# A change to a kernel

A Trainium2 kernel in raw Bass. Each change is traced through the code before it is run; then its result is given, and at the end why.

## The inputs

From the reference program:

~~~python
D_MODEL = 1024
BATCH = 1
SEQ = 256
DEPTH = 2
N_META = 16
BLOCK = 128
META_PAD = BLOCK - N_META
RMS_EPS = 1e-6
NEG_INF = -1e30
LRU_WIDTH = D_MODEL // 2
LRU_HEADS = 8
LRU_BLOCK_W = LRU_WIDTH // LRU_HEADS
CONV_W = 4
LRU_C = 8.0
ATT_HEADS = 8
ATT_KV_HEADS = 2
ATT_HEAD_DIM = 64
WINDOW = 128
ROPE_THETA = 500000.0
ROT_DIM = ATT_HEAD_DIM // 4
Q_WIDTH = ATT_HEADS * ATT_HEAD_DIM
KV_WIDTH = ATT_KV_HEADS * ATT_HEAD_DIM
AB_IN_WIDTH = 2 * LRU_WIDTH + Q_WIDTH + 2 * KV_WIDTH
AB_OUT_WIDTH = LRU_WIDTH + Q_WIDTH
SPLIT_AB = (LRU_WIDTH, 2 * LRU_WIDTH, 2 * LRU_WIDTH + Q_WIDTH, 2 * LRU_WIDTH + Q_WIDTH + KV_WIDTH)
RET_HEADS = 4
RET_QK_DIM = D_MODEL // RET_HEADS
RET_V_DIM = 2 * D_MODEL // RET_HEADS
RET_THETA = 10000.0
RET_IN_WIDTH = 6 * D_MODEL
SPLIT_RET = (D_MODEL, 2 * D_MODEL, 4 * D_MODEL)
D_FF = -(-8 * D_MODEL // (3 * 256)) * 256
F32 = jnp.float32
HEAD_DIM = 64
ROT_DIM_2 = HEAD_DIM // 4
DIFF_HEADS = 4
DIFF_VDIM = 2 * HEAD_DIM
SB_HEADS = 8
def setup_inputs(seed=0):
    out = dict(first_inputs(seed))
    for name, value in second_inputs(seed + 1).items():
        if name != "x":
            out[name + "_2"] = value
    return out
def setup_inputs(seed=0):
    import zlib
    import numpy as np
    out = dict(_drawn_inputs(seed))
    spreads = {}
    factors = {'mix_norm_ab': 2.922,
     'lru_b_a': 27.203,
     'lru_b_i': 8.0,
     'q_norm': 8.0,
     'k_norm': 8.0,
     'attn_sinks': 200.0,
     'lam_q1_2': 2.756,
     'diff_norm_g_2': 65.484,
     'g_ffn1_pre_2': 17.481,
     'g_ffn1_post_2': 109.022,
     'g_mix_post_2': 60.013,
     'g_ffn2_pre_2': 18.774,
     'g_ffn2_post_2': 139.637,
     'mix_norm_ret': 26.409,
     'ffn_norm': 5.404,
     'w_moba_o_2': 3.43,
     'g_mix_pre_2': 3.689}
    for name, (base, spread) in spreads.items():
        noise = np.random.default_rng([zlib.crc32(name.encode()), seed]).standard_normal(out[name].shape)
        drawn = base * np.exp(spread * noise) if base else spread * noise
        out[name] = __import__('jax').numpy.asarray(drawn.astype(out[name].dtype))
    for name, factor in factors.items():
        out[name] = (out[name] * factor).astype(out[name].dtype)
    return out
~~~

## The kernel

This version passes the check below. Parts that the changes do not touch are left out, as marked.

~~~python
import math
from contextlib import ExitStack
import numpy as np
import concourse.bass as bass
from concourse import mybir
F32 = mybir.dt.float32
F32R = mybir.dt.float32r
ALU = mybir.AluOpType
ACT = mybir.ActivationFunctionType
AX = mybir.AxisListType
P = 128
D = 1024
KT = D // P
META = 16
# ... lines 15 to 17 left out
FF = 2816
# ... lines 19 to 21 left out
NDN = FF // 256
SLOTS = 4
AHEAD = 2
CH = 2048
EPS = 1e-6
NEG = -1e30
LAYERS = 2
ROT = 16
TOK = [(0, META), (META, META + P), (META + P, T1)]
C_ID, C_TRI, C_ONE, C_PERM, C_NEGC, C_NEGT = (i * P for i in range(6))
# ... lines 32 to 43 left out
NA = 66
G2 = NA
# ... lines 46 to 62 left out
    half = ROT // 2
# ... lines 64 to 70 left out
    for tb in range(2):
# ... lines 72 to 93 left out
PLAN = [("in0", 7), ("out0", 4), ("gu0", NGU), ("dn0", NDN), ("in1", 24), ("out1", 8), ("gu1", NGU), ("dn1", NDN)]
# ... lines 95 to 97 left out
BASE, _n = {}, 0
for _name, _c in PLAN:
    BASE[_name] = _n
# ... lines 101 to 107 left out
POST_END = [BASE[_n] + dict(PLAN)[_n] for _n in ("dn2", "wout0", "dn3", "dn4", "wout1", "dn5")]
EVB = {"in1": 0}
def build_program(nc, a):
    es = ExitStack()
    with es:
# ... lines 113 to 123 left out
        hT, _ = new("hT", [P, KT, T1])
        xn_hi, xn_at = new("xn_hi", [P, KT * T1], F32R)
        xn_lo, _ = new("xn_lo", [P, KT * T1], F32R)
# ... lines 127 to 135 left out
        misc, _ = new("misc", [P, 16])
        tokc, _ = new("tokc", [P, 16])
# ... lines 138 to 150 left out
        gs, ysb, junk, sq4 = layer_map(y_at, [("gs", [P, 2, 2, 512]), ("ysb", [P, 2, D]), ("junk", [P, D]),
                                             ("sq4", [P, 2, D])], y_end)
        x_nat, va, vb = layer_map(y_at, [("x_nat", [P, 3, D]), ("va", [P, P]), ("vb", [P, P])], y_end)
        out_sb, = layer_map(y_at, [("out_sb", [P, 2, D])], y_end)
        y0, e0, pt0, pts0, lru_w, c0, xsq, lamv, lamc = layer_map(y_at, [("y0", [P, 10, T1]), ("e0", [P, 8, 432]), ("pt0", [P, 4, 384]),
                                                           ("pts0", [P, T1]), ("lru_w", [P, 8, P]), ("c0", [P, M_W]), ("xsq", [P, D]), ("lamv", [P, 4, 2 * 64]), ("lamc", [P, 8])], y_end)
# ... lines 157 to 170 left out
        e2_at = y_at + 4 * (2048 + 2 * D + D + 2 * D)
        gt, = layer_map(y_at, [("gt", [P, 3, 2, D])], e2_at)
# ... lines 173 to 176 left out
        rcol, scol = tokc[:, 0:2], tokc[:, 2:4]
        rcol8 = tokc[:, 10:12]
        ssq, ystd, yrstd = tokc[:, 4:6], tokc[:, 6:8], tokc[:, 8:10]
        ps = es.enter_context(nc.psum_tensor("banks", [P, 8 * 512], F32))
        def bank(b, n=1):
            return ps[:, b * 512:(b + n) * 512].rearrange("p (b c) -> p b c", c=512)
        ident, tri, ones = cst[:, C_ID:C_ID + P], cst[:, C_TRI:C_TRI + P], cst[:, C_ONE:C_ONE + P]
        perm, negc, negt = cst[:, C_PERM:C_PERM + P], cst[:, C_NEGC:C_NEGC + P], cst[:, C_NEGT:C_NEGT + P]
        ident_r, negc_r, negt_r, band_r = (mask_r[:, n, :] for n in range(4))
        sgn = cst[:, C_SGN:C_SGN + 384]
        eps_c, zero_c, one_c, qg8 = misc[:, 0:1], misc[:, 1:2], misc[:, 2:3], misc[:, 3:4]
        nlam = [misc[:, 4 + l:5 + l] for l in range(2)]
        sinks = misc[:, 8:16]
        S = {}
        def sem(name):
            S[name] = es.enter_context(nc.semaphore(name))
        for name in """in_x in_va in_vb memd xsd dgr rbc rcp0 ed ea hrs kd0 ptd pta yrnh raw_q raw_r raw_h w_h0 w_l0 lru_s in_cst in_lru in_ret out_dram raw0 raw1 raw2 raw3 w_hi w_lo pe_chunk pe_tile h_ready stat std rstd
            xh xl g1 silu silur act ah al evac hsq hacc
# ... lines 195 to 201 stand in the diff
        def chain(e, name):
            count = counts.setdefault(name, [0])
            def link(ins):
                count[0] += 1
                ins.then_inc(S[name], 1)
                e.wait_ge(S[name], count[0])
            return link
        counts = {}
        def sweep(e, base, start, peel, loops, tail, body):
            for k in range(start, start + peel):
                body(base + k, 0, k)
# ... lines 213 to 219 left out
        def load(e, n0, i, src, shape):
            if n0 >= SLOTS:
                e.wait_ge(S["pe_chunk"], n0 - SLOTS + 1 + 4 * i)
# ... lines 223 to 225 left out
        def split_hi(n0, i):
# ... lines 227 to 231 left out
            nc.scalar.activation(w_hi[:, n0 % SLOTS, :], raw[:, n0 % SLOTS, :], ACT.Copy).then_inc(S["w_hi"], 1)
# ... lines 233 to 244 left out
        def pe_narrow(e, n0, i, k0, t, first=None, halves=(0, 1)):
            e.wait_ge(S["w_lo"], n0 + 1 + 4 * i)
            pairs = [(m, kt) for m in halves for kt in range(KT)]
            if first is not None:
                pairs = [(m, kt) for kt in range(KT) for m in halves]
            for m, kt in pairs:
                if first is not None and m == 0:
                    e.wait_ge(S[first[0]], first[1] + kt + 1)
                last = product(e, 2 * (k0 % 2) + m, n0 % SLOTS, kt * 256 + m * P, xn_hi[:, kt * t:(kt + 1) * t],
                               xn_lo[:, kt * t:(kt + 1) * t], t, kt == 0, kt == KT - 1)
            if 1 in halves:
                last.then_inc(S["pe_chunk"], 1)
        def pe_wide(e, n0, k, chunks, xh, xl, t, xt0=0, i=0, ready=None, free=None, order=range(8)):
            e.wait_ge(S["w_lo"], n0 + 1 + 4 * i)
            for m in order:
                if k == 0 and free:
                    free(m)
                for j in range(2):
# ... lines 263 to 270 left out
                    last = product(e, m, n0 % SLOTS, j * D + m * P, o, l, t, k == 0 and j == 0,
# ... lines 272 to 274 left out
            last.then_inc(S["pe_chunk"], 1)
        def wait_tile(e, w, m):
# ... lines 277 to 279 left out
            else:
                e.wait_ge(S["pe_chunk"], BASE[name] + dict(PLAN)[name])
        pe, act, dve, pool, sp = nc.tensor, nc.scalar, nc.vector, nc.gpsimd, nc.sync
# ... lines 283 to 288 left out
        def hv(kt, off, t):
            return hT[:, kt, off:off + t]
        def pool_sumsq(s, pi, t):
            for kt in range(KT):
# ... lines 293 to 297 left out
                else:
                    pool.wait_ge(S["hacc"], 8 * (pi - 1) + kt)
                    pool.tensor_tensor(sacc[:, 0:t], sacc[:, 0:t], hsq[:, kt % 2, 0:t], ALU.add).then_inc(S["hacc"], 1)
# ... lines 301 to 303 left out
        def act_std(s, t):
            act.wait_ge(S["stat"], s + 1)
            act.activation(std[:, 0:t], ps[:, 7 * 512:7 * 512 + t], ACT.Sqrt, bias=eps_c, scale=1.0 / D).then_inc(S["std"], 1)
        def dve_rstd(s, t):
            dve.wait_ge(S["std"], s + 1)
            dve.reciprocal(rstd[:, 0:t], std[:, 0:t]).then_inc(S["rstd"], 1)
            dve.wait_ge(S["rstd"], s + 1)
        def act_fill(pi, g0, base, off, t):
            for kt in range(KT):
                act.wait_ge(S["h_ready"], 8 * pi + kt + 1)
                if kt == 6:
                    act.wait_ge(S["pe_chunk"], base)
                act.activation(xn_hi[:, kt * t:(kt + 1) * t], hv(kt, off, t), ACT.Copy,
                               scale=gcol[:, g0 + kt:g0 + kt + 1]).then_inc(S["xh"], 1)
                if pi > 1 or kt >= 2:
                    act.wait_ge(S["hacc"], 8 * (pi - 1) + kt - 1)
                act.activation(hsq[:, kt % 2, 0:t], hv(kt, off, t), ACT.Square).then_inc(S["hsq"], 1)
# ... lines 321 to 325 left out
        def dve_residual(w, fill=None, off=0, t=T1):
            for m in range(KT):
                wait_tile(dve, w, m)
                dve.tensor_tensor(hv(m, off, t), hv(m, off, t), ps[:, m * 512:m * 512 + t], ALU.add).then_inc(S["h_ready"], 1)
# ... lines 330 to 333 left out
        def ring(f, u):
            return 2 * ((RING0[f] + u) % 3)
        def down_banks(f):
            a0, a1 = ring(f, 8), ring(f, 9)
            return a0, a0 + 1, a1, a1 + 1
        def turn_banks(f):
            return ring(f, 10), ring(f, 10) + 1, 6, 7
        def tok(x, kt, tb):
            return x[:, kt * T2 + tb * P:kt * T2 + tb * P + P]
        def hcol(kt, tb):
            return hT[:, kt, META + tb * P:META + tb * P + P]
# ... lines 345 to 358 left out
        def pe_turn(j, tb, b):
            for half, done in enumerate(("yva", "yvd")):
                pe.wait_ge(S[done], 2 * j + tb + 1)
                for n in range(4):
                    at = (b + half) * 512 + n * P
                    c = (4 * half + n) * P
                    ins = pe.transpose(ps[:, at:at + P], ysb[:, tb, c:c + P], ident)
                ins.then_inc(S["yT"], 1)
        def pe_xffn(f, j):
            fi, base, dn = f - 2, BASE[f"gu{f}"], BASE[f"dn{f}"]
            def quarter(n0, u, q, tb, fill):
                b, slot = ring(f, u) + tb, n0 % SLOTS
                pe.wait_ge(S["w_lo"], n0 + 1)
                for i in range(4):
# ... lines 373 to 375 left out
                    w = slice(i * 512, (i + 1) * 512)
                    last = token_product(b, tok(xn_hi, kt, tb), tok(xn_lo, kt, tb), [w_hi[:, slot, w]], [w_lo[:, slot, w]],
                                         kt == 0, kt == KT - 1)
                return last
            def turn(g):
                for tb in range(2):
                    pe.wait_ge(S["gact"], 12 * fi + 2 * g + tb + 1)
                    if g:
                        pe.wait_ge(S["fl"], 12 * fi + 2 * (g - 1) + tb + 1)
                    for n in range(2 if g == NGRP - 1 else 4):
                        at = (6 + tb) * 512 + n * P
                        ins = pe.transpose(ps[:, at:at + P], gs[:, g % 2, tb, n * P:(n + 1) * P], ident)
# ... lines 388 to 391 left out
            if f > 2:
                pe_turn(j, 1, 6)
# ... lines 394 to 396 left out
            for q in range(2):
                quarter(base + q, 0, q, 1, True).then_inc(S["pe_chunk"], 1)
            for u in range(1, 11):
                for q in range(2):
                    for tb in range(2):
                        if q == 0 and u >= 3:
                            pe.wait_ge(S["gact" if (u - 3) % 2 else "gsil"], 12 * fi + 2 * ((u - 3) // 2) + tb + 1)
# ... lines 404 to 406 left out
                        if tb:
                            last.then_inc(S["pe_chunk"], 1)
# ... lines 409 to 421 left out
            a0, _, a1, _ = down_banks(f)
            def down(k, j2, tb):
                kt, slot = 2 * k + j2, (dn + k) % SLOTS
                w = [slice(j2 * D + h * 512, j2 * D + (h + 1) * 512) for h in range(2)]
                return token_product((a0, a1)[tb], tok(act_hi, kt, tb), tok(act_lo, kt, tb), [w_hi[:, slot, x] for x in w],
                                     [w_lo[:, slot, x] for x in w], kt == 0, kt == NFF - 1)
            for k in range(NDN - 2):
                pe.wait_ge(S["w_lo"], dn + k + 1)
                pe.wait_ge(S["fl"], 12 * fi + 2 * (k // 2) + 2)
                for j2 in range(2):
                    for tb in range(2):
                        if k == 0 and j2 == 0:
                            pe.wait_ge(S["gact" if tb else "gsil"], 12 * fi + 10)
                        last = down(k, j2, tb)
# ... lines 436 to 441 stand in the diff
                pe.wait_ge(S["fl"], 12 * fi + 12)
                for j2 in range(2):
                    last = down(k, j2, 0)
            last.then_inc(S["ymm"], 1)
# ... lines 446 to 452 stand in the diff
            fi, base = f - 2, BASE[f"gu{f}"]
            def silu(g):
                u = 2 * g
                c = 512 if g < NGRP - 1 else 256
                for tb in range(2):
                    if tb:
                        act.wait_ge(S["pe_chunk"], base + 2 * u + 2)
                    else:
                        act.wait_ge(S["gmm"], 11 * fi + u + 1)
                    if g >= 2:
                        act.wait_ge(S["gT"], 12 * fi + 2 * (g - 2) + tb + 1)
                    b = (ring(f, u) + tb) * 512
                    act.activation(gs[:, g % 2, tb, 0:c], ps[:, b:b + c], ACT.Silu, scale=rcol[:, tb:tb + 1]).then_inc(S["gsil"], 1)
            def hidden_hi(g):
                n = 4 if g < NGRP - 1 else 2
                for tb in range(2):
                    act.wait_ge(S["gT"], 12 * fi + 2 * g + tb + 1)
                    b = (6 + tb) * 512
                    act.activation(hidden(act_hi, g, tb, n), ps[:, b:b + n * P].rearrange("p (n t) -> p n t", t=P),
                                   ACT.Copy).then_inc(S["fh"], 1)
            for c in range(2 * 11 + NDN):
                if c or f == 2:
                    split_hi(base + c + AHEAD, 0)
                if c == 4:
                    act.wait_ge(S["stat"], s + 1)
                    act.activation(scol, ps[:, 7 * 512:7 * 512 + 4].rearrange("p (n two) -> p n two", two=2)[:, :, 0], ACT.Sqrt,
                                   bias=eps_c, scale=1.0 / D).then_inc(S["std"], 1)
                    act.wait_ge(S["rstd"], s + 1)
                    silu(0)
                elif c in (6, 10, 14, 18, 22):
                    silu((c - 2) // 4)
                if c in (9, 13, 17, 21, 23, 24):
# ... lines 485 to 490 stand in the diff
            fi, base = f - 2, BASE[f"gu{f}"]
            def gated(g):
                u = 2 * g + 1 if g < NGRP - 1 else 2 * g
                c, at = (512, 0) if g < NGRP - 1 else (256, 256)
                for tb in range(2):
                    if tb:
                        dve.wait_ge(S["pe_chunk"], base + 2 * u + 2)
                    else:
                        dve.wait_ge(S["gmm"], 11 * fi + u + 1)
                    dve.wait_ge(S["gsil"], 12 * fi + 2 * g + tb + 1)
                    b = (ring(f, u) + tb) * 512 + at
# ... lines 502 to 504 left out
            def hidden_lo(g):
                n = 4 if g < NGRP - 1 else 2
                for tb in range(2):
                    dve.wait_ge(S["fh"], 12 * fi + 2 * g + tb + 1)
                    b = (6 + tb) * 512
                    dve.tensor_tensor(hidden(act_lo, g, tb, n), ps[:, b:b + n * P].rearrange("p (n t) -> p n t", t=P),
                                      hidden(act_hi, g, tb, n).bitcast(F32), ALU.subtract).then_inc(S["fl"], 1)
            for c in range(2 * 11 + NDN):
                if c or f == 2:
                    split_lo(base + c + AHEAD, 0)
                if c == 4:
                    dve.wait_ge(S["std"], s + 1)
                    dve.reciprocal(rcol, scol).then_inc(S["rstd"], 1)
# ... lines 518 to 522 left out
        def act_post(j, banks, g0, ahead=None):
            def scale(tb):
                a = banks[tb] * 512
                act.wait_ge(S["ymm"] if tb == 0 else S["pe_chunk"], j + 1 if tb == 0 else POST_END[j])
                act.activation(junk[:, :], ps[:, a:a + 1024], ACT.Square, accum_out=ssq[:, tb:tb + 1]).then_inc(S["ysq"], 1)
                act.wait_ge(S["ysq"], 2 * j + tb + 1)
                act.activation(ystd[:, tb:tb + 1], ssq[:, tb:tb + 1], ACT.Sqrt, bias=eps_c, scale=1.0 / D).then_inc(S["yst"], 1)
            def leave(tb):
                a = banks[tb] * 512
                act.wait_ge(S["yrs"], 2 * j + tb + 1)
                act.activation(ysb[:, tb, 0:512], ps[:, a:a + 512], ACT.Copy, scale=yrstd[:, tb:tb + 1]).then_inc(S["yva"], 1)
            def fill_hi(kt, tb):
                if g0 is None:
                    return
                act.wait_ge(S["h2"], 16 * j + 8 * tb + kt + 1)
                act.activation(tok(xn_hi, kt, tb), hcol(kt, tb), ACT.Copy, scale=gcol[:, g0 + kt:g0 + kt + 1]).then_inc(S["x2h"], 1)
            scale(0)
            leave(0)
            for kt in range(4):
                fill_hi(kt, 0)
            scale(1)
            fill_hi(4, 0)
            leave(1)
            for kt in range(5, KT):
                fill_hi(kt, 0)
            if ahead:
                split_hi(ahead, 0)
            for kt in range(KT):
                fill_hi(kt, 1)
            if g0 is not None:
                for tb in range(2):
                    for half in range(2):
                        act.activation(sq4[:, tb, half * 512:(half + 1) * 512].rearrange("p (n t) -> p n t", t=P),
                                       hT[:, 4 * half:4 * half + 4, META + tb * P:META + tb * P + P], ACT.Square).then_inc(S["sq2"], 1)
        def dve_post(j, banks, turned, gy, g0, ahead=None):
            def leave(tb):
                a = banks[tb] * 512
                dve.wait_ge(S["ymm"] if tb == 0 else S["pe_chunk"], j + 1 if tb == 0 else POST_END[j])
                dve.wait_ge(S["yst"], 2 * j + tb + 1)
                dve.reciprocal(yrstd[:, tb:tb + 1], ystd[:, tb:tb + 1]).then_inc(S["yrs"], 1)
                dve.wait_ge(S["yrs"], 2 * j + tb + 1)
                dve.tensor_scalar(ysb[:, tb, 512:1024], ps[:, a:a + 512], yrstd[:, tb:tb + 1], None, ALU.mult).then_inc(S["yvd"], 1)
            def add(kt, tb):
                dve.wait_ge(S["yT"], 4 * j + 2 * tb + kt // 4 + 1)
                b = turned[2 * tb + kt // 4] * 512 + (kt % 4) * P
                dve.scalar_tensor_tensor(out=hcol(kt, tb), in0=ps[:, b:b + P], scalar=gcol[:, gy + kt:gy + kt + 1], in1=hcol(kt, tb),
                                         op0=ALU.mult, op1=ALU.add).then_inc(S["h2"], 1)
            def fill_lo(kt, tb):
                if g0 is None:
                    return
                dve.wait_ge(S["x2h"], 16 * j + 8 * tb + kt + 1)
                dve.scalar_tensor_tensor(out=tok(xn_lo, kt, tb), in0=hcol(kt, tb), scalar=gcol[:, g0 + kt:g0 + kt + 1],
                                         in1=tok(xn_hi, kt, tb).bitcast(F32), op0=ALU.mult, op1=ALU.subtract).then_inc(S["x2l"], 1)
            leave(0)
            for kt in range(KT):
                add(kt, 0)
                if kt:
                    fill_lo(kt - 1, 0)
                if kt == 4:
                    leave(1)
            fill_lo(KT - 1, 0)
            if ahead:
                split_lo(ahead, 0)
            for kt in range(KT):
                add(kt, 1)
# ... lines 588 to 593 stand in the diff
            pool.tensor_tensor(sq4[:, :, 0:512], sq4[:, :, 0:512], sq4[:, :, 512:1024], ALU.add).then_inc(S["sa2"], 1)
            pool.wait_ge(S["sa2"], 3 * j + 1)
            pool.tensor_tensor(sq4[:, :, 0:256], sq4[:, :, 0:256], sq4[:, :, 256:512], ALU.add).then_inc(S["sa2"], 1)
            pool.wait_ge(S["sa2"], 3 * j + 2)
            pool.wait_ge(S["stat"], s)
            pool.tensor_tensor(sacc[:, 0:T2].rearrange("p (n t) -> p n t", t=P), sq4[:, :, 0:128], sq4[:, :, 128:256],
                               ALU.add).then_inc(S["sa2"], 1)
        def sp_xffn(f, w_gate, w_up, w_dn):
            gv = w_gate.rearrange("(k p) c -> p k c", p=P)
            uv = w_up.rearrange("(k p) c -> p k c", p=P)
            base = BASE[f"gu{f}"]
            for c in range(20):
                g, q = c // 4, c % 2
                v = uv if c % 4 >= 2 else gv
                load(sp, base + c, 0, v[:, 4 * q:4 * q + 4, 512 * g:512 * g + 512], (4, 512))
            for q in range(2):
                n0 = base + 20 + q
                sp.wait_ge(S["pe_chunk"], n0 - SLOTS + 1)
                both = raw[:, n0 % SLOTS, :].rearrange("p (k c) -> p k c", c=512)
                sp.dma_start(both[:, :, 0:256], gv[:, 4 * q:4 * q + 4, 2560:2816]).then_inc(raw_in[n0 % SLOTS], 16)
                sp.dma_start(both[:, :, 256:512], uv[:, 4 * q:4 * q + 4, 2560:2816]).then_inc(S[f"raw_up{q}"], 16)
            sp_wide(BASE[f"dn{f}"], w_dn.rearrange("(k p) c -> p k c", p=P), NDN, 0, 0)
        def pe_ffn(f, s, pi, x, t):
# ... lines 617 to 624 left out
            def down(n0, i, k0):
# ... lines 626 to 631 left out
                pe_wide(pe, n0, k0, NDN, act_hi, act_lo, t, i=i, ready=ready, free=free,
                        order=[4, 5, 6, 7, 0, 1, 2, 3] if k0 == 0 else range(8))
            sweep(pe, dn, 0, 1, 2, 2, down)
        def dve_ffn(f, s, t):
            rs = rstd[:, 0:t]
            def gu(n0, i, k0):
                if k0 < 2:
                    split_lo(n0 + AHEAD, i)
# ... lines 640 to 643 left out
                if k0 % 2 == 0:
                    if c >= 2:
                        dve.wait_ge(S["al"], NPAIR * f + c - 1 + 2 * i)
                    dve.wait_ge(S["pe_chunk"], n0 + 1 + 4 * i)
                    dve.tensor_tensor(g, bank(0, 2)[:, :, 0:t], rep(rs, 2, t), ALU.mult).then_inc(S["g1"], 1)
                else:
                    dve.wait_ge(S["pe_chunk"], n0 + 1 + 4 * i)
                    dve.wait_ge(S["silur"], NPAIR * f + c + 1 + 2 * i)
                    dve.tensor_tensor(g, g, bank(2, 2)[:, :, 0:t], ALU.mult).then_inc(S["act"], 1)
                if k0 >= 2:
                    split_lo(n0 + AHEAD, i)
            sweep(dve, BASE[f"gu{f}"], 0, 2, 5, 0, gu)
            sweep(dve, BASE[f"dn{f}"], 0, 1, 2, 2, lambda n0, i, k0: split_lo(n0 + AHEAD, i))
        def act_ffn(f, s, t):
            def gu(n0, i, k0):
                split_hi(n0 + AHEAD, i)
# ... lines 660 to 666 left out
                else:
# ... lines 668 to 670 left out
                    act.activation(dst, g, ACT.Copy).then_inc(S["ah"], 1)
            sweep(act, BASE[f"gu{f}"], 0, 2, 5, 0, gu)
            sweep(act, BASE[f"dn{f}"], 0, 1, 2, 2, lambda n0, i, k0: split_hi(n0 + AHEAD, i))
# ... lines 674 to 719 left out
        def sp_in0(k):
            n0 = BASE["in0"] + k
            if n0 >= SLOTS:
                sp.wait_ge(S["pe_chunk"], n0 - SLOTS + 1)
            dst = raw[:, n0 % SLOTS, :].rearrange("p (k c) -> p k c", c=256)
            if k in (3, 5):
                v = a["ab_w_in"][0].rearrange("(k p) c -> p k c", p=P)
                for n in range(4):
                    m, kv = n // 2, n % 2
                    c = 1024 + 256 * kv + 64 * (k - 3) + 64 * m
                    sp.dma_start(dst[:, :, 64 * n:64 * n + 64], v[:, :, c:c + 64]).then_inc(S["raw_q" if k == 3 else "raw_r"] if n else raw_in[n0 % SLOTS], 16)
            elif k == 0:
                sp.dma_start(dst[:, 0:4, :], in0_cols(k)[:, 0:4, :]).then_inc(raw_in[n0 % SLOTS], 16)
                sp.dma_start(dst[:, 4:8, :], in0_cols(k)[:, 4:8, :]).then_inc(S["raw_h"], 16)
            else:
                sp.dma_start(dst, in0_cols(k)).then_inc(raw_in[n0 % SLOTS], 16)
        def sp_start():
            sp.dma_start(cst[:, 0:P], tab_c[:, 0:P]).then_inc(S["in_x"], 16)
            sp.dma_start(x_nat[0:META, 0, :], a["meta_tokens"]).then_inc(S["in_x"], 16)
            sp.dma_start(x_nat[:, 1, :], a["x"][0][0:P, :]).then_inc(S["in_x"], 16)
            sp.dma_start(x_nat[:, 2, :], a["x"][0][P:2 * P, :]).then_inc(S["in_x"], 16)
            sp_in0(0)
            sp_in0(1)
            sp.dma_start(cst[:, P:C_W], tab_c[:, P:C_W]).then_inc(S["in_cst"], 16)
            for row, src, rows in vb_rows:
                sp.dma_start(vb[row:row + rows, :], src.rearrange("l (k p) -> (l k) p", p=P)).then_inc(S["in_vb"], 16)
            for k in range(2, 7):
                sp_in0(k)
        def act_start():
# ... lines 749 to 753 left out
            def fill_hi(kt):
                act.wait_ge(S["h_ready"], kt + 1)
                act.activation(xn_hi[:, kt * T1:(kt + 1) * T1], ps[:, kt * 512:kt * 512 + T1], ACT.Copy,
                               scale=gcol[:, G_MIX0 + kt:G_MIX0 + kt + 1]).then_inc(S["xh"], 1)
            def first_hi(half, landed, done):
                act.wait_ge(landed, 16)
                c = slice(1024 * half, 1024 * half + 1024)
                act.activation(w_hi[:, 0, c], raw[:, 0, c], ACT.Copy).then_inc(S[done], 1)
# ... lines 762 to 772 left out
            act.activation(sdx, ssx, ACT.Sqrt, bias=eps_c, scale=1.0 / D).then_inc(S["xsd"], 1)
        def pool_start():
            pool.memset(xp[:, :, 0:3], 0.0).then_inc(S["memz"], 1)
            pool.memset(lru_w[:, :, :], 0.0).then_inc(S["memz"], 1)
            for n, name in enumerate(("lam_q1_2", "lam_k1_2", "lam_q2_2", "lam_k2_2")):
                pool.dma_start(lamv[:, n, :], a[name].rearrange("l d -> (l d)").partition_broadcast(P)).then_inc(S["in_lru"], 16)
            pool.dma_start(sinks, a["attn_sinks"].rearrange("l d -> (l d)").partition_broadcast(P)).then_inc(S["in_lru"], 16)
# ... lines 780 to 792 left out
        def pe_start():
# ... lines 794 to 804 left out
            pe.transpose(ps[:, 7 * 512 + 288:7 * 512 + 288 + NA], va[0:NA, :], ident[0:NA, 0:NA]).then_inc(S["vecT"], 1)
        def dve_start():
# ... lines 807 to 813 left out
            def token_tile(kt):
                dve.wait_ge(S["xT"], kt + 1)
                dve.tensor_copy(hT[:, kt, :], ps[:, kt * 512:kt * 512 + T1]).then_inc(S["h_ready"], 1)
# ... lines 817 to 1208 left out
        def act_l0():
# ... lines 1210 to 1212 left out
            def heads_std(q, j0, j1, at):
                act.wait_ge(S["sqm0"], q)
                w = 2 * (j1 - j0)
                for n, (lo, hi) in enumerate(TOK):
                    m = hi - lo
                    ins = act.activation(hr0[0:m, n, 2 * j0:2 * j1], ps[0:m, at + w * n:at + w * (n + 1)], ACT.Sqrt, bias=eps_c[0:m],
                                         scale=r2x[0:m, n:n + 1])
                ins.then_inc(S["hrs"], 1)
            def exponentials(g):
# ... lines 1222 to 1224 left out
                for s in range(4):
                    c, b = 4 * g + s, GROUP_BANKS[g][s] * 512
                    for n, (lo, hi, m) in enumerate(TCOLS):
                        ins = act.activation(e0[0:m, c, lo:hi], ps[0:m, b + lo:b + hi], ACT.Exp, bias=sm0[0:m, 1, n, c:c + 1],
                                             scale=f0[0:m, n, c:c + 1], accum_out=sm0[0:m, 2, n, c:c + 1])
# ... lines 1230 to 1251 left out
            for kt in range(4):
# ... lines 1253 to 1255 left out
                act.activation(li[:, kt, :], ps[:, b + 512:b + 512 + T1], ACT.Sigmoid,
                               bias=gcol[:, G_BI + kt:G_BI + kt + 1]).then_inc(S["lru_r"], 1)
# ... lines 1258 to 1775 left out
        def dve_m2(l):
# ... lines 1777 to 1797 left out
            for c in range(18):
# ... lines 1799 to 1804 left out
                    dve.tensor_scalar(rcol8, rcol, 0.125, None, ALU.mult).then_inc(S["qs8"], 1)
                if c in COPY_QK:
                    g = COPY_QK[c]
                    dve.wait_ge(S["qtr"], 6 * l + g + 1)
                    dve.tensor_copy(qkT[:, 4 * g:4 * g + 4, :], ps[:, 3072:4096].rearrange("p (n t) -> p n t", t=T2)).then_inc(S["qcp"], 1)
# ... lines 1810 to 1813 left out
            def first(n):
                kind, part = BATCH[n]
                dve.wait_ge(S["sc2"], 6 * l + n + 1)
                if kind == "sb":
                    e = e2.rearrange("p (m c) -> p m c", c=384)
                    dve.wait_ge(S["sb1"], 2 * l + STICK[n] + 1)
                    link(dve.scalar_tensor_tensor(out=e, in0=banks(n, 0, 384), scalar=0.0, in1=e, op0=ALU.max, op1=ALU.add))
                    dve.tensor_tensor(e, e, rep(sgn, 4, 384), ALU.mult).then_inc(S["sb2"], 1)
                else:
# ... lines 1823 to 1825 left out
                    dve.tensor_scalar(sm2[:, 0, c:c + 8], sm2[:, 0, c:c + 8], -0.125, None, ALU.mult).then_inc(S["mx2"], 1)
            def weights(n):
# ... lines 1828 to 1831 left out
                dve.wait_ge(S["ex2"], 4 * l + SOFT[n] + 1)
                r = sm2[:, 2, c:c + 8]
                link(dve.reciprocal(r, sm2[:, 1, c:c + 8]))
                if kind == "diff":
# ... lines 1836 to 1846 left out
                    ins.then_inc(S["pr2"], 1)
                else:
# ... lines 1849 to 1852 left out
                    ins.then_inc(S["pr2"], 1)
            def leave_heads(n):
                kind, part = BATCH[n]
                dve.wait_ge(S["pv2"], 6 * l + n + 1)
                t = QT[kind] + 2 * part
                dve.tensor_copy(qkT[:, t:t + 2, :], bank(6, 2)[:, :, 0:T2]).then_inc(S["ov2"], 1)
# ... lines 1859 to 1887 left out
            def projected(x, tb):
                if tb:
                    dve.wait_ge(S["pe_chunk"], wo + 2 * x + 2)
                else:
                    dve.wait_ge(S["wmm"], 3 * l + x + 1)
            def gated(x, tb):
                dve.wait_ge(S["sig"], 3 * l + x + 1)
# ... lines 1895 to 1897 left out
                dve.tensor_tensor(g, g, ps[:, b:b + 1024], ALU.mult).then_inc(S["mg"], 1)
# ... lines 1899 to 1903 left out
            dve.wait_ge(S["mg"], 4 * l + 4)
            link(dve.tensor_tensor(gt[:, 1, 1, :], gt[:, 1, 1, :], gt[:, 2, 1, :], ALU.add))
            def merge(tb):
                dve.wait_ge(S["sig"], 3 * l + 3)
                projected(2, tb)
                if tb == 0:
                    dve.wait_ge(S["mga"], l + 1)
                for half in range(2):
# ... lines 1912 to 1915 left out
                    dve.tensor_tensor(g, g, gt[:, 1, tb, c], ALU.add).then_inc(S["mpc"], 1)
            def merged_lo(tb, half):
                dve.wait_ge(S["mxh"], 4 * l + 2 * tb + half + 1)
                b = (4 + 2 * tb + half) * 512
                dve.tensor_tensor(tok4(xn_lo, 4 * half, tb), ps[:, b:b + 512].rearrange("p (n t) -> p n t", t=P),
                                  tok4(xn_hi, 4 * half, tb).bitcast(F32), ALU.subtract).then_inc(S["mxl"], 1)
# ... lines 1922 to 1928 left out
        def act_m2(l):
# ... lines 1930 to 1932 left out
            def leave_qk(g):
                if g >= 2:
                    act.wait_ge(S["qtr"], 6 * l + g - 1)
                r = rcol
                if g == 2:
                    act.wait_ge(S["qs8"], l + 1)
                    r = rcol8
                for tb in range(2):
                    if tb:
                        act.wait_ge(S["pe_chunk"], base + 2 * g + 2)
                    else:
                        act.wait_ge(S["mgm"], 15 * l + g + 1)
                    b = (mix_bank(l, g) + tb) * 512
                    act.activation(qn[:, g % 2, tb, :], ps[:, b:b + 512], ACT.Copy, scale=r[:, tb:tb + 1]).then_inc(S["qev"], 1)
            for c in range(18):
                if c:
                    split_hi(base + c + AHEAD, 0)
                if c == 4:
                    act.wait_ge(S["stat"], s + 1)
                    act.activation(scol, ps[:, 7 * 512:7 * 512 + 4].rearrange("p (n two) -> p n two", two=2)[:, :, 0], ACT.Sqrt,
                                   bias=eps_c, scale=1.0 / D).then_inc(S["std"], 1)
# ... lines 1954 to 1958 left out
            def first(n):
                kind, part = BATCH[n]
                e = e2[:, :]
                if kind == "sb":
                    e3 = e.rearrange("p (m c) -> p m c", c=384)
                    act.wait_ge(S["sc2"], 6 * l + n + 1)
                    link(act.activation(e3, banks(n, 0, 384), ACT.Abs))
                    link(act.activation(e, e, ACT.Exp, scale=-1.0))
                    act.activation(e, e, ACT.Ln, bias=one_c).then_inc(S["sb1"], 1)
                    return
                act.wait_ge(S["mx2"], 4 * l + SOFT[n] + 1)
                for q, lo, hi in ((0, 0, 128), (1, 128, 384)):
                    for m in range(4):
                        c, b = 8 * n + 4 * q + m, (4 + m) * 512
                        ins = act.activation(e[:, m * 384 + lo:m * 384 + hi], ps[:, b + lo:b + hi], ACT.Exp,
                                             bias=sm2[:, 0, c:c + 1], scale=0.125, accum_out=sm2[:, 1, c:c + 1])
                ins.then_inc(S["ex2"], 1)
            def second(n):
                kind, part = BATCH[n]
                if kind == "sb":
                    act.wait_ge(S["sbe"], 2 * l + STICK[n] + 1)
                    act.activation(p2.rearrange("p (m c) -> p m c", c=384), banks(n, 0, 384), ACT.Exp).then_inc(S["sbw"], 1)
                else:
                    c = 2 if kind == "diff" else 4
                    act.wait_ge(S["tr2"], 4 * l + SOFT[n] + 1)
                    act.activation(p2[:, 0:c * 384].rearrange("p (m c) -> p m c", c=384), banks(n, 0, 384, c),
                                   ACT.Copy).then_inc(S["ptc2"], 1)
            def attention_hi(x, t):
                act.activation(tiles(mo_hi[x], T2), qkT[:, t:t + 4, :], ACT.Copy).then_inc(S["m_hi"], 1)
            for n in range(6):
                c = 18 + 2 * n
                split_hi(base + c + AHEAD, 0)
                if n == 4:
                    act.wait_ge(S["dsm"], l + 1)
                    act.activation(t2b[:, :, :], ps[:, 2048:3072].rearrange("p (n t) -> p n t", t=T2), ACT.Sqrt,
                                   bias=eps_c, scale=1.0 / P).then_inc(S["dstd"], 1)
                first(n)
                if n == 3:
                    act.wait_ge(S["ov2"], 6 * l + 3)
                    act.activation(t1b[:, :, :], qkT[:, 0:4, :], ACT.Square).then_inc(S["dsq"], 1)
                split_hi(base + c + 1 + AHEAD, 0)
                second(n)
                if n == 4:
                    act.wait_ge(S["ov2"], 6 * l + 4)
                    attention_hi(0, 8)
            def gates(i):
                act.activation(gt[:, i, :, :], gt[:, i, :, :], ACT.Sigmoid).then_inc(S["sig"], 1)
            wo = BASE[f"wo{l}"]
            act.wait_ge(S["ov2"], 6 * l + 6)
            attention_hi(1, 16)
            split_hi(wo + AHEAD, 0)
            act.wait_ge(S["dnorm"], l + 1)
            attention_hi(2, 0)
            act.wait_ge(S["gev"], 6 * l + 6)
            gates(1)
            split_hi(wo + 1 + AHEAD, 0)
            gates(2)
            gates(0)
            for k in range(2, 6):
                split_hi(wo + k + AHEAD, 0)
            for tb in range(2):
                for half in range(2):
                    act.wait_ge(S["mtr"], 4 * l + 2 * tb + half + 1)
                    b = (4 + 2 * tb + half) * 512
                    act.activation(tok4(xn_hi, 4 * half, tb), ps[:, b:b + 512].rearrange("p (n t) -> p n t", t=P),
                                   ACT.Copy).then_inc(S["mxh"], 1)
            wide_straight(act, BASE[f"wout{l}"], 4, split_hi)
            act.activation(misc[:, 6:7], one_c, ACT.Sqrt)
            act_post(3 * l + 1, (wo_bank(l, 0), wo_bank(l, 1)), G2 + 64 + 8 * l, BASE[f"gu{3 + 2 * l}"] + AHEAD)
        def pool_m2(l):
            link = chain(pool, "chain_pool")
            for n, g in enumerate(ROPED):
                pool.wait_ge(S["qev"], 12 * l + 2 * g + 2)
                if n + l:
                    pool.wait_ge(S["qrp"], 4 * l + n)
# ... lines 2034 to 2041 left out
                pool.tensor_tensor(x[:, :, :, 0:16], ta[:, :, :, :], tb[:, :, :, :], ALU.add).then_inc(S["qrp"], 1)
            pool.wait_ge(S["mg"], 4 * l + 3)
            pool.tensor_tensor(gt[:, 1, 0, :], gt[:, 1, 0, :], gt[:, 2, 0, :], ALU.add).then_inc(S["mga"], 1)
            pool_fill(3 * l + 1, 5 + 3 * l)
        def sp_m2(l):
            v = a["w_in_2"][l].rearrange("(k p) c -> p k c", p=P)
            base = BASE[f"mix{l}"]
            for c in range(30):
                g, q = c // 2, c % 2
                load(sp, base + c, 0, v[:, 4 * q:4 * q + 4, MIX_COLS[g]:MIX_COLS[g] + 512], (4, 512))
            for x, w in enumerate(("w_sb_o_2", "w_moba_o_2", "w_diff_o_2")):
                sp_wide(BASE[f"wo{l}"] + 2 * x, a[w][l].rearrange("(k p) c -> p k c", p=P), 2, 0, 0)
            sp_wide(BASE[f"wout{l}"], a["w_out_2"][l].rearrange("(k p) c -> p k c", p=P), 4, 0, 0)
        W = {f"gu{f}": a["ffn_w_gu"][f] for f in range(2)}
        block = es.enter_context(nc.Block())
        @block.sync
        def _(e):
            sp_start()
            sp_out0()
            sp_ffn(0, W["gu0"][:, 0:FF], W["gu0"][:, FF:2 * FF], a["ffn_w_down"][0])
            sp_in("in1", a["ret_w_in"][0], 4, 5, 0)
            sp_wide(BASE["out1"], a["ret_w_out"][0].rearrange("(k p) c -> p k c", p=P), 0, 2, 0)
            sp_ffn(1, W["gu1"][:, 0:FF], W["gu1"][:, FF:2 * FF], a["ffn_w_down"][1])
            for l in range(LAYERS):
# ... lines 2066 to 2076 stand in the diff
            pe_l0()
            pe_ffn(0, 0, 1, 1, T1)
            pe_l1()
            pe_ffn(1, 2, 3, 3, T2)
            for l in range(LAYERS):
# ... lines 2082 to 2094 stand in the diff
            act_l0()
            act_ffn(0, 0, T1)
            act_fill(2, G_RET, BASE["in1"], 0, T1)
            act_l1()
            act_ffn(1, 2, T2)
            act_fill(4, G2, BASE["gu2"], META, T2)
            for l in range(LAYERS):
                act_xffn(2 + 2 * l, 3 + 3 * l)
# ... lines 2103 to 2112 stand in the diff
            dve_l0()
            dve_ffn(0, 0, T1)
            dve_residual(1, (2, G_RET, 0, T1))
            dve_l1()
            dve_ffn(1, 2, T2)
            dve_residual(3, (4, G2, META, T2), META, T2)
            for l in range(LAYERS):
                dve_xffn(2 + 2 * l, 3 + 3 * l)
                dve_post(3 * l, down_banks(2 + 2 * l)[1::2], turn_banks(2 + 2 * l), G2 + 16 + 8 * l, G2 + 32 + 8 * l,
# ... lines 2122 to 2132 stand in the diff
            pool_l0()
            pool_ffn(0, T1)
            pool_sumsq(1, 2, T1)
            pool_l1()
            pool_ffn(1, T2)
            pool_sumsq(3, 4, T2)
            for l in range(LAYERS):
                pool_fill(3 * l, 4 + 3 * l)
                pool_m2(l)
                if l + 1 < LAYERS:
                    pool_fill(3 * l + 2, 6 + 3 * l)
_OUT = (1, SEQ, D)
# ... lines 2145 to 2159 left out
~~~

## The check

Each version is built for the chip and then run in the instruction-level simulator with its race detector on. The run must end, and the outputs must be finite and agree with the reference within bounds. A version can fail by a data race, a semaphore race, a deadlock, NaN or inf, wrong values, a read of memory that it has not written, or a refusal by the build. The simulator fills memory that was never written with NaN and refuses most reads of bytes that still belong to an earlier tile. The race detector takes semaphore waits and drains, with what follows from them, as order. Queue order serves between TensorE's matmuls and transposes, except in the row-tile case below; on another engine it does not order a compute instruction's write after an earlier compute instruction's read, whatever the distance. It also counts as data races, when nothing orders them, two engines on one PSUM bank and 32-partition quadrant, reads included; two matmuls from different row tiles of one tiling mode into one bank and quadrant; and two Pool instructions in which different Q7 cores both read or both write the same 16 partitions, the cores being counted from each operand's start partition. A wait on an engine's compute instruction covers its earlier compute instructions. Most reads of SBUF or PSUM bytes last written under another tensor's name are refused, padding included.

## Change 1, to the kernel above

~~~diff
--- before.py
+++ after.py
@@ -195,7 +195,7 @@
             raw_up0 raw_up1 gmm gsil gact gT fh fl ymm ysq yst yrs yva yvd yT h2 x2h x2l sq2 sa2 vecT gains xT memz masks hb0 xcd gate_mm
             lru_r lru_i lru_a lru_m lru_b scan gelu yrnn sqm0 perm0 rc0 vn0 sc0
             mx0 ex0 pr0 tr0 pv0 xcat_h xcat_l retsil ropeq ropek vtr vnc rsc rpt rpv rcp rss rsq rsm rstdr ron rog rog_hi
-            fcopy_act sc2 mxh mxl sig qs8 mgm qev qrp qtr qcp vev gev wmm mg mga mpc mtr mx2 ex2 pr2 tr2 ptc2 pv2 ov2 sb1 sb2 sbe sbw dsq dsm
+            fcopy_act in_gy sc2 mxh mxl sig qs8 mgm qev qrp qtr qcp vev gev wmm mg mga mpc mtr mx2 ex2 pr2 tr2 ptc2 pv2 ov2 sb1 sb2 sbe sbw dsq dsm
             dstd dnorm m_hi m_lo chain_dve chain_pool chain_act lamd fint fcopy""".split():
             sem(name)
         raw_in = [S[f"raw{j}"] for j in range(4)]
@@ -436,6 +436,13 @@
                 last.then_inc(S["pe_chunk"], 1)
                 if k < 2:
                     turn(4 + k)
+                if f == 5 and k == 6:
+                    pe.wait_ge(S["fl"], 12 * fi + 12)
+                    for tb in range(2):
+                        for kt in range(KT):
+                            b = (ring(5, 10), 6)[tb] * 512 + kt * P
+                            ins = pe.transpose(ps[:, b:b + P], hcol(kt, tb), ident)
+                        ins.then_inc(S["fint"], 1)
             jp = j + 1
             for k in (NDN - 2, NDN - 1):
                 pe.wait_ge(S["w_lo"], dn + k + 1)
@@ -446,7 +453,7 @@
             for k in (NDN - 2, NDN - 1):
                 for j2 in range(2):
                     last = down(k, j2, 1)
-                    if (k, j2) == (NDN - 1, 0):
+                    if (k, j2) == (NDN - 1, 0) and f < 5:
                         pe_turn(jp, 0, ring(f, 10))
                 last.then_inc(S["pe_chunk"], 1)
         def act_xffn(f, s):
@@ -485,6 +492,10 @@
                     hidden_hi((9, 13, 17, 21, 23, 24).index(c))
                 if c == 2 * 11 + NDN - 3:
                     act.activation(misc[:, 6:7], one_c, ACT.Sqrt)
+                if f == 5 and c in (2 * 11 + 8, 2 * 11 + 9):
+                    tb = c - 2 * 11 - 8
+                    act.wait_ge(S["fint"], tb + 1)
+                    act.activation(out_sb[:, tb, :].rearrange("p (b c) -> p b c", c=512), bank((ring(5, 10), 6)[tb], 2), ACT.Copy).then_inc(S["fcopy_act"], 1)
         def hidden(x, g, tb, n):
             return x[:, 4 * g * T2:(4 * g + n) * T2].rearrange("p (n t) -> p n t", t=T2)[:, :, tb * P:tb * P + P]
         def dve_xffn(f, s):
@@ -588,6 +599,44 @@
                 if kt:
                     fill_lo(kt - 1, 1)
             fill_lo(KT - 1, 1)
+        fin_sq, fin_bias = tokc[:, 12:16], misc[:, 8:10]
+        fin_gain, fin_y = ysb[:, 0, :], sq4
+        def final_ready(e, tb):
+            e.wait_ge(S["ymm"] if tb == 0 else S["pe_chunk"], 6 if tb == 0 else POST_END[5])
+        def final_half(tb, half):
+            b = (down_banks(5)[2 * tb] + half) * 512
+            return ps[:, b:b + 512]
+        def act_final():
+            for tb in range(2):
+                final_ready(act, tb)
+                for half in range(2):
+                    if half:
+                        act.wait_ge(S["yvd"], 10 + 2 * tb + 1)
+                    c = 2 * tb + half
+                    act.activation(junk[:, 512 * half:512 * half + 512], final_half(tb, half), ACT.Square,
+                                   accum_out=fin_sq[:, c:c + 1]).then_inc(S["ysq"], 1)
+                act.wait_ge(S["ysq"], 10 + 2 * tb + 2)
+                act.wait_ge(S["yva"], 10 + tb + 1)
+                act.activation(ystd[:, tb:tb + 1], fin_sq[:, 2 * tb + 1:2 * tb + 2], ACT.Sqrt, bias=fin_bias[:, tb:tb + 1],
+                               scale=4.0 / D).then_inc(S["yst"], 1)
+        def dve_final():
+            dve.wait_ge(S["in_gy"], 16)
+            for tb in range(2):
+                final_ready(dve, tb)
+                dve.tensor_tensor(fin_y[:, tb, 512:1024], final_half(tb, 1), fin_gain[:, 512:1024], ALU.mult).then_inc(S["yvd"], 1)
+                dve.wait_ge(S["ysq"], 10 + 2 * tb + 1)
+                dve.tensor_scalar(fin_bias[:, tb:tb + 1], fin_sq[:, 2 * tb:2 * tb + 1], 4.0 / D, 4 * EPS, ALU.mult,
+                                  ALU.add).then_inc(S["yva"], 1)
+                dve.tensor_tensor(fin_y[:, tb, 0:512], final_half(tb, 0), fin_gain[:, 0:512], ALU.mult).then_inc(S["yvd"], 1)
+                dve.wait_ge(S["yst"], 10 + tb + 1)
+                dve.reciprocal(yrstd[:, tb:tb + 1], ystd[:, tb:tb + 1]).then_inc(S["yrs"], 1)
+                dve.wait_ge(S["yrs"], 10 + tb + 1)
+                dve.wait_ge(S["yvd"], 10 + 2 * tb + 2)
+                dve.wait_ge(S["fcopy_act"], tb + 1)
+                for half in range(2):
+                    c = slice(512 * half, 512 * half + 512)
+                    dve.scalar_tensor_tensor(out=out_sb[:, tb, c], in0=fin_y[:, tb, c], scalar=yrstd[:, tb:tb + 1], in1=out_sb[:, tb, c],
+                                             op0=ALU.mult, op1=ALU.add).then_inc(S["fcopy"], 1)
         def pool_fill(j, s):
             pool.wait_ge(S["x2l"], 16 * j + 16)
             pool.wait_ge(S["sq2"], 4 * j + 4)
@@ -2066,11 +2115,13 @@
                 sp_xffn(2 + 2 * l, a["ffn1_wg_2"][l], a["ffn1_wu_2"][l], a["ffn1_wd_2"][l])
                 sp_m2(l)
                 sp_xffn(3 + 2 * l, a["ffn2_wg_2"][l], a["ffn2_wu_2"][l], a["ffn2_wd_2"][l])
-            for tt in range(2):
-                sp.wait_ge(S["fcopy"], tt + 1)
-                sp.wait_ge(S["fcopy_act"], tt + 1)
-                sp.dma_start(a["out"][0, tt * P:(tt + 1) * P, :], out_sb[:, tt, :]).then_inc(S["out_dram"], 16)
-            sp.wait_ge(S["out_dram"], 32)
+            sp.dma_start(fin_gain, a["g_ffn2_post_2"][1].partition_broadcast(P)).then_inc(S["in_gy"], 16)
+            for tb in range(2):
+                for half in range(2):
+                    c = slice(512 * half, 512 * half + 512)
+                    sp.wait_ge(S["fcopy"], 2 * tb + half + 1)
+                    sp.dma_start(a["out"][0, tb * P:(tb + 1) * P, c], out_sb[:, tb, c]).then_inc(S["out_dram"], 16)
+            sp.wait_ge(S["out_dram"], 64)
         @block.tensor
         def _(e):
             pe_start()
@@ -2082,13 +2133,6 @@
                 pe_xffn(2 + 2 * l, 3 * l - 1)
                 pe_m2(l)
                 pe_xffn(3 + 2 * l, 3 * l + 1)
-            pe_turn(5, 1, 6)
-            for tt in range(2):
-                for kt in range(KT):
-                    pe.wait_ge(S["h2"], 16 * 5 + 8 * tt + kt + 1)
-                    b = ring(5, 8 + 2 * tt) * 512 + kt * P
-                    ins = pe.transpose(ps[:, b:b + P], hT[:, kt, META + tt * P:META + (tt + 1) * P], ident)
-                ins.then_inc(S["fint"], 1)
         @block.scalar
         def _(e):
             act_start()
@@ -2103,10 +2147,9 @@
                 act_post(3 * l, down_banks(2 + 2 * l)[0::2], G2 + 32 + 8 * l, BASE[f"mix{l}"] + AHEAD)
                 act_m2(l)
                 act_xffn(3 + 2 * l, 5 + 3 * l)
-                act_post(3 * l + 2, down_banks(3 + 2 * l)[0::2], *((G2 + 8 * (l + 1), BASE["gu4"] + AHEAD) if l + 1 < LAYERS else (None,)))
-            for tt in range(2):
-                act.wait_ge(S["fint"], tt + 1)
-                act.activation(out_sb[:, tt, 0:512], ps[:, ring(5, 8 + 2 * tt) * 512:ring(5, 8 + 2 * tt) * 512 + 512], ACT.Copy).then_inc(S["fcopy_act"], 1)
+                if l + 1 < LAYERS:
+                    act_post(3 * l + 2, down_banks(3 + 2 * l)[0::2], G2 + 8 * (l + 1), BASE["gu4"] + AHEAD)
+            act_final()
         @block.vector
         def _(e):
             dve_start()
@@ -2122,11 +2165,9 @@
                          BASE[f"mix{l}"] + AHEAD)
                 dve_m2(l)
                 dve_xffn(3 + 2 * l, 5 + 3 * l)
-                dve_post(3 * l + 2, down_banks(3 + 2 * l)[1::2], turn_banks(3 + 2 * l), G2 + 80 + 8 * l,
-                         *((G2 + 8 * (l + 1), BASE["gu4"] + AHEAD) if l + 1 < LAYERS else (None,)))
-            for tt in range(2):
-                e.wait_ge(S["fint"], tt + 1)
-                e.tensor_copy(out_sb[:, tt, 512:1024], ps[:, ring(5, 8 + 2 * tt) * 512 + 512:ring(5, 8 + 2 * tt) * 512 + 1024]).then_inc(S["fcopy"], 1)
+                if l + 1 < LAYERS:
+                    dve_post(3 * l + 2, down_banks(3 + 2 * l)[1::2], turn_banks(3 + 2 * l), G2 + 80 + 8 * l, G2 + 8 * (l + 1), BASE["gu4"] + AHEAD)
+            dve_final()
         @block.gpsimd
         def _(e):
             pool_start()
~~~

### Trace

1. Hunks in order.
 - Semaphore list: adds `in_gy`.
 - `pe_xffn`: at `f == 5 and k == 6`, 16 transposes of `hcol` into banks `ring(5,10)`, +1, 6 and 7; increments `fint`.
 - `pe_xffn` tail: `pe_turn(jp, 0, …)` only for `f < 5`.
 - `act_xffn`: at c = 30 and 31, copies those banks to `out_sb`; increments `fcopy_act`.
 - New `act_final` and `dve_final`: `tokc[:,12:16]`, `misc[:,8:10]`, `ysb[:,0,:]`, `sq4`; semaphores `ysq`, `yva`, `yst`, `yrs`, `yvd`, `fcopy`.
 - SP: gain DMA into `ysb[:,0,:]`, four output DMAs, `out_dram` 64.
 - PE, ACT, DVE blocks: the old final turn, transposes, copies and post of j = 5 go.

2. Transposes at k = 6. NDN = 2816/256 = 11, so the loop runs k = 0..8 and k = 6 occurs once, in f = 5. Are the target banks free? `ring` yields the pair bases 0, 2 and 4, and u = 8, 9, 10 give three different pairs. `down_banks(5)` holds the u = 8 and u = 9 pairs, so the u = 10 pair is apart from the open down accumulation. Its last readers are `silu(5)` and `gated(5)`. `turn(5)`, issued at k = 1, waits `gact` at 12*fi + 2*5 + tb + 1, so up to 12*fi + 12, which follows both readers. Banks 6 and 7 were last written by `turn(5)` and read by `hidden_hi(5)` and `hidden_lo(5)`; the new `pe.wait_ge(S["fl"], 12 * fi + 12)` is the last `hidden_lo`, itself behind `fh`. No bank conflict, and no `has_written` bits of the down groups are cleared, since zero regions are per bank.

3. Is `hcol` final then? Its last writers are the adds of `dve_post` with j = 4. The fill waits inside `quarter` are left out. Another path exists, printed in part: `pool_fill` waits `x2l` at 16*j + 16, which follows `add(7,1)`; its sums lead through `stat`, `std` and `rcol` to `gsil` and `gact`, which PE has waited on. No later writer of hT remains, because the j = 5 post is gone. The residual is therefore settled.

4. Deadlock at c = 30? dn chunk k is base + 22 + k, so k = 6 is base + 28. ACT at c = 30 first issues `split_hi(base + 32)`, the last of the 33 chunks; its slot is that of chunk base + 28. PE increments `pe_chunk` for it at k = 6 before the new wait. PE's `fl` then needs `hidden_lo(5)`, whose place in the DVE loop is left out. It needs `hidden_hi(5)`, issued by ACT at c = 24. Any DVE trip through c = 30 needs at most the chunk ACT has just split. So `fint` arrives whichever trip holds it. At c = 31 the split is past the last chunk, as in the old loop; its guard is unseen, but the call is unchanged. PE's k = 9 and 10 use chunks base + 31 and base + 32, already split before ACT blocks. No cycle.

5. `out_sb` is 2048 floats at `y_at`, precisely the bytes of `gs`. Does an overwrite meet a `gs` reader? The last reader is `turn(5)` on PE, which precedes `fint` on PE. DVE's in-place `gated` was covered by `gact`. ACT writes all 1024 columns of each tb under the name `out_sb`, and DVE reads only after `fcopy_act >= tb + 1`. `bank(b, 2)` and the rearranged output are both [128, 2, 512]. Names agree.

6. The gain DMA writes `ysb[:,0,:]` (y_at + 8 KiB, beyond `out_sb`). Its previous reader is `pe_turn(4, 0, …)`, before f = 5's chunks. SP issued f = 5's loads, and `load` waits `pe_chunk` of chunks in that FFN, which covers the earlier PE transposes. The j = 4 writers of `ysb` were waited on by those transposes. j = 5 no longer writes it. DVE waits `in_gy >= 16`, the full single increment, and the DMA skill page makes that a proof of landing. The broadcast source is a read with repeats, which is permitted.

7. Final PSUM reads. Let a0 and a1 be the pairs. tb = 0: ACT half 0 reads a0 while DVE half 1 reads a0+1. ACT half 1 waits `yvd` 11; DVE half 0 waits `ysq` 11. tb = 1: ACT a1 and DVE a1+1, then `yvd` 13 and `ysq` 13. If one engine runs ahead to tb = 1, it is on a different pair. PE still writes a1 during tb = 0, and `pe_chunk >= POST_END[5]` guards it. `ymm` 6 is the f = 5 increment. The PSUM page counts read against read as a collision; every such pair is separated by bank or wait.

8. Counts. j = 0..4 leaves `ysq`, `yst`, `yrs`, `yva` and `yvd` at 10 each. `ysq` then takes 11, 12, 13, 14; ACT's waits are 12 and 14. `yvd` takes 11, 12 then 13, 14, and DVE waits 12 and 14. `yst` and `yrs` take 11, 12. `yva` changes incrementer from ACT to DVE: can an old increment meet the new wait, or the new one an old wait? PE in `pe_turn(4,1,6)` waits `yva` and `yvd` 10 before f = 5's `ymm`, and DVE's increment follows `ymm` 6. Ordered. `fcopy` takes 1..4, matching SP's `2 * tb + half + 1`; 4 × 16 = 64.

9. Same-engine hazards. ACT's Sqrt waits both `ysq` and `yva`; DVE's reciprocal waits `yst`, then its own `yrs` before use as scalar, and `yvd` before reading `fin_y`. `junk` is rewritten for tb = 1 after the `ysq` 12 wait. `sq4` was last read by Pool for j = 4; that leads through `stat` and `std` to DVE. `fin_bias` lies on `sinks`, an input of the first attention layer; its readers are largely left out, and long chains through PE separate them. `tokc[:,12:16]` is in none of the printed slices.

10. Values. Half 0's sum goes into the bias as 4*s0/D + 4*EPS, half 1 by scale 4/D: the root is 2*sqrt(mean + eps), so the reciprocal is half the usual. That halves the branch. The old path used `gcol` at G2 + 80 + 8; whether `gains` halves that column is left out. An FFN before and after the mixer, with a dedicated `gains` semaphore, fits a half-step residual, and the doubling is applied consistently to eps too. `g_ffn2_post_2[1]` is layer l = 1, along the free axis as token layout needs.

11. Operands: each DVE instruction has at most one PSUM input; SBUF inputs all start at partition 0; `tensor_scalar` has two immediates. Removed waits on `yT`, `h2` for j = 5 went with their increments, and Pool already skipped that fill.

12. Weighing: nothing printed fails. The riskiest access is the early transpose into banks 6 and 7 amid the down phase, closed by `pe.wait_ge(S["fl"], 12 * fi + 12)`. The remaining doubt is the unseen half factor and unseen users of the borrowed columns. The forecast is a pass.

Verdict before the run: it passes the check (chance of passing: 86 in 100).

### Result

The version passed the check. It also gave the right result on a Trainium2 chip.

## Why change 1 passed

A near version deadlocked:

~~~text
DeadlockException: Deadlock detected!
simulate(): machine quiescent with 38 timeline(s) still parked — deadlock:
  core 0 I-12940: parked on SemWait { wait: SyncWait { sync_type: semaphore, id: 128, ant_name: Some("raw3"), wait_mode: sem_ge_imm, wait_value: Some(880), wait_reg: None }, receive_overhead_ns: 8 }
  core 0 I-14988: parked on SemWait { wait: SyncWait { sync_type: semaphore, id: 129, ant_name: Some("w_hi"), wait_mode: sem_ge_imm, wait_value: Some(219), wait_reg: None }, receive_overhead_ns: 7 }
[cut]
~~~

From that version to this one:

~~~diff
--- before.py
+++ after.py
@@ -2149,5 +2149,5 @@
                 act_xffn(3 + 2 * l, 5 + 3 * l)
                 if l + 1 < LAYERS:
-                    act_post(3 * l + 2, down_banks(3 + 2 * l)[0::2], G2 + 8 * (l + 1))
+                    act_post(3 * l + 2, down_banks(3 + 2 * l)[0::2], G2 + 8 * (l + 1), BASE["gu4"] + AHEAD)
             act_final()
         @block.vector
@@ -2167,5 +2167,5 @@
                 dve_xffn(3 + 2 * l, 5 + 3 * l)
                 if l + 1 < LAYERS:
-                    dve_post(3 * l + 2, down_banks(3 + 2 * l)[1::2], turn_banks(3 + 2 * l), G2 + 80 + 8 * l, G2 + 8 * (l + 1))
+                    dve_post(3 * l + 2, down_banks(3 + 2 * l)[1::2], turn_banks(3 + 2 * l), G2 + 80 + 8 * l, G2 + 8 * (l + 1), BASE["gu4"] + AHEAD)
             dve_final()
         @block.gpsimd
~~~

The easiest place to break was the rewritten call for j = 2. The old code passed `G2 + 8 * (l + 1)` and `BASE["gu4"] + AHEAD` together by unpacking; the new code must repeat both. It does, in `act_post` and in `dve_post`.

The second value matters because `act_xffn` and `dve_xffn` split under `if c or f == 2:`. For f = 4 the trip c = 0 is skipped, so chunk `BASE["gu4"] + 2` is split only by `if ahead:` in the two posts. This rule comes from the code.

The near version dropped that argument in both calls. Summing the printed plan and loop sizes (7+4+22+11, 24+8+22+11, 22+11, 30+6+4, 22+11; two gu sizes taken from the loops) puts `BASE["gu4"]` at 215, so chunk 217 was never split. `w_hi` would then hold 217 before the split of 218 and 218 after it. The parked `w_hi` wait for 219 is likely `split_lo` of chunk 218, and `raw3` 880 = 16 × 55 is likely `split_hi` of chunk 219. What held back that load is not visible: 36 parked timelines and part of `load` are cut. Restoring the argument ended the deadlock.

The trace in hindsight. The pass was decided mainly by step 2 (banks of the early transposes, behind `fl` at 12 * fi + 12), step 4 (no cycle at c = 30) and step 8 (counts).

The trace never checked that the j = 2 posts keep `BASE["gu4"] + AHEAD`, the one place a run shows breaking; step 11 handles only the waits removed for j = 5.

Steps resting on left-out lines: step 3 (the fill waits), step 4 (where DVE runs `hidden_lo(5)`, the split's guard), step 9 (readers of `sinks`) and step 10 (the halved gain, inferred). The pass settles these for the simulator's schedule and values, and the chip run gave the right result too.

To carry over. When a call with conditionally unpacked arguments is rewritten under an `if`, check that every argument survives. Here, match each pipeline trip skipped by `if c or f == 2` to the call that splits that chunk instead.
